# A change to a kernel

A Trainium2 kernel in raw Bass. Each change is traced through the code before it is run; then its result is given, and at the end why.

## The inputs

From the reference program:

~~~python
D_MODEL = 1024
BATCH = 1
SEQ = 1024
DEPTH = 2
DEC_BATCH = 8
DEC_SEQ = 1
PAST_LEN = 256
PAGE_SIZE = 128
N_MIXERS = 2
N_A_LAYERS = (DEPTH + 1) // 2
N_B_LAYERS = DEPTH // 2
WINDOWS = (128, 512, 2048)
DILATIONS = (1, 4, 16)
N_GROUPS = 3
A_HEADS = 8
A_HEAD_DIM = 64
A_BLOCK = 128
R_HEADS = 4
R_QK_DIM = D_MODEL // R_HEADS
R_V_DIM = 2 * R_QK_DIM
R_CHUNK = 128
FFN_HIDDEN = ((8 * D_MODEL + 3 * 256 - 1) // (3 * 256)) * 256
ROPE_THETA = 10000.0
EPS = 1e-6
kernel_name = "dilated_window_retention_hybrid_step"
_drawn_inputs = setup_inputs
def setup_inputs(seed: int = 0) -> dict:
    key = jax.random.key(seed)
    ks = jax.random.split(key, 24)
    f32 = jnp.float32
    def nrm(k, shape, scale):
        return scale * jax.random.normal(k, shape, f32)
    a_width = A_HEADS * A_HEAD_DIM
    r_in = R_HEADS * (2 * R_QK_DIM + 2 * R_V_DIM)
    return {
        "x_prompt": nrm(ks[0], (BATCH, SEQ, D_MODEL), 1.0),
        "x_sample": nrm(ks[1], (DEC_BATCH, DEC_SEQ, D_MODEL), 1.0),
        "cache_kv_g0": nrm(ks[2], (N_A_LAYERS, DEC_BATCH, min(WINDOWS[0], PAST_LEN), 2, A_HEADS, A_HEAD_DIM), 1.0),
        "cache_kv_g1": nrm(ks[3], (N_A_LAYERS, DEC_BATCH, min(WINDOWS[1], PAST_LEN), 2, A_HEADS, A_HEAD_DIM), 1.0),
        "cache_kv_g2": nrm(ks[4], (N_A_LAYERS, DEC_BATCH, min(WINDOWS[2], PAST_LEN), 2, A_HEADS, A_HEAD_DIM), 1.0),
        "state_retention": nrm(ks[5], (N_B_LAYERS, DEC_BATCH, R_HEADS, R_QK_DIM, R_V_DIM), 1.0),
        "mix_norm": 1.0 + nrm(ks[6], (DEPTH, D_MODEL), 0.1),
        "ffn_norm": 1.0 + nrm(ks[7], (DEPTH, D_MODEL), 0.1),
        "a_w_qkv": nrm(ks[8], (N_A_LAYERS, D_MODEL, N_GROUPS * 3 * a_width), D_MODEL ** -0.5),
        "a_q_norm": 1.0 + nrm(ks[9], (N_A_LAYERS, N_GROUPS, A_HEAD_DIM), 0.1),
        "a_k_norm": 1.0 + nrm(ks[10], (N_A_LAYERS, N_GROUPS, A_HEAD_DIM), 0.1),
        "a_w_o": nrm(ks[11], (N_A_LAYERS, a_width, D_MODEL), a_width ** -0.5),
        "r_w_in": nrm(ks[12], (N_B_LAYERS, D_MODEL, r_in), D_MODEL ** -0.5),
        "r_out_norm": 1.0 + nrm(ks[13], (N_B_LAYERS, R_HEADS, R_V_DIM), 0.1),
        "r_w_o": nrm(ks[14], (N_B_LAYERS, R_HEADS * R_V_DIM, D_MODEL), (R_HEADS * R_V_DIM) ** -0.5),
        "f_w_gate": nrm(ks[15], (DEPTH, D_MODEL, FFN_HIDDEN), D_MODEL ** -0.5),
        "f_w_up": nrm(ks[16], (DEPTH, D_MODEL, FFN_HIDDEN), D_MODEL ** -0.5),
        "f_w_down": nrm(ks[17], (DEPTH, FFN_HIDDEN, D_MODEL), FFN_HIDDEN ** -0.5),
    }
def setup_inputs(seed=0):
    import zlib
    import numpy as np
    out = dict(_drawn_inputs(seed))
    spreads = {}
    factors = {'a_q_norm': 2.956}
    for name, (base, spread) in spreads.items():
        noise = np.random.default_rng([zlib.crc32(name.encode()), seed]).standard_normal(out[name].shape)
        drawn = base * np.exp(spread * noise) if base else spread * noise
        out[name] = __import__('jax').numpy.asarray(drawn.astype(out[name].dtype))
    for name, factor in factors.items():
        out[name] = (out[name] * factor).astype(out[name].dtype)
    return out
~~~

## The kernel

This version passes the check below. Parts that the changes do not touch are left out, as marked.

~~~python
from contextlib import ExitStack
import concourse.bass as bass
from concourse import mybir
F32 = mybir.dt.float32
F32R = mybir.dt.float32r
ALU = mybir.AluOpType
ACT = mybir.ActivationFunctionType
AX = mybir.AxisListType
P = 128
D = 1024
KC = D // P
NS, NP = 8, 1024
T = NS + NP
# ... lines 14 to 18 left out
G, H, DH = 3, 8, 64
AW = H * DH
# ... lines 21 to 25 left out
SLOTS = 3
CS = 3
RS = 4
# ... lines 29 to 54 left out
C_ORDER = (2, 3, 4, 5, 6, 7, 0, 1)
# ... lines 56 to 75 left out
def trunk(nc, x, w, c, kv_cache, state_in, y, kv_p, kv_s, ret_p, ret_s, scratch):
    qkv_dram, acc_dram, q_dram, k_dram, v_dram, g_dram = scratch
    ctx = ExitStack()
    def sb(name, shape, dt=F32, scope=None):
        return (scope or ctx).enter_context(nc.sbuf_tensor(name, shape, dt))
# ... lines 81 to 119 left out
    B = ExitStack()
# ... lines 121 to 123 left out
    B = ExitStack()
    rw = sb("rw", [P, RW, 2 * TS], scope=B)
    un = sb("un", [P, 4, TS], scope=B)
    xs2 = sb("xs2", [P, KC, NS], scope=B)
    B.close()
# ... lines 129 to 134 left out
    A = ExitStack()
    hH = sb("hH", [P, KC, T], F32R, A)
    hL = sb("hL", [P, KC, T], F32R, A)
    B = ExitStack()
    xs0 = sb("xs0", [P, KC, NS], scope=B)
    B.close()
# ... lines 141 to 144 left out
    A = ExitStack()
    bS = sb("bS", [P, 2, NS, H], scope=A)
    bl = sb("bl", [NS * H, 4], scope=A)
    B = ExitStack()
    bK = sb("bK", [P, 2, 2, AW], scope=B)
    bQ = sb("bQ", [P, 2, 2, AW], scope=B)
# ... lines 151 to 153 left out
    qkv = sb("qkv", [P, QS, 3, AW], scope=B2)
    aq = sb("aq", [P, 4, P], scope=B2)
    ak = sb("ak", [P, 2, 4, P], scope=B2)
    sc = sb("sc", [P, 2, H, 2 * P], scope=B2)
    pt = sb("pt", [P, H, 2, P], scope=B2)
    al = sb("al", [P, 2, H, DH + 2], scope=B2)
    B2.close()
    B2 = ExitStack()
    cb = sb("cb", [P, CS, G, H, DH + 2], scope=B2)
    cw = sb("cw", [P, 2, G, H], scope=B2)
    cm = sb("cm", [P, 4, H], scope=B2)
    cp = sb("cp", [P, AW], scope=B2)
    bV = sb("bV", [P, NS, 2, AW], scope=B2)
    B2.close()
    B.close()
    B = ExitStack()
# ... lines 170 to 178 stand in the diff
    kd = sb("kd", [P, 2, 2, P], scope=A)
    qd = sb("qd", [P, 2, 2, P], scope=A)
    sT = sb("sT", [P, 2, P], scope=A)
    state = sb("state", [P, 2, RV], scope=A)
    rsq = sb("rsq", [P, 4, P], scope=A)
    rr = sb("rr", [P, 2, P], scope=A)
# ... lines 185 to 195 left out
    head_tables = sb("head_tables", [P, 2 * P + 1 + 2 * NP // P], scope=A)
# ... lines 197 to 204 left out
    decay = head_tables[:, 2 * P:2 * P + 1 + 2 * NP // P]
    g1 = decay[:, 0:1]
    kdec = [decay[:, 1 + ch:2 + ch] for ch in range(NP // P)]
    grow = [decay[:, 9 + ch:10 + ch] for ch in range(NP // P)]
    top.close()
    ps = ctx.enter_context(nc.psum_tensor("ps", [P, 8, 512], F32))
# ... lines 211 to 218 left out
    table_loaded = sem("table_loaded")
# ... lines 220 to 238 left out
    cb_loaded = [sem(f"cb_loaded{b}") for b in range(CS)]
    c_max, c_step, cm_done, cw_exp, co_ready, co_turned, o_hi, o_lo = (sem(n) for n in ("c_max", "c_step", "cm_done", "cw_exp", "co_ready", "co_turned", "o_hi", "o_lo"))
# ... lines 241 to 243 left out
    b_scored, b_turned, b_step, b_exp, b_pturned, b_masked, b_pv, b_diag, b_out = (
        sem(n) for n in ("b_scored", "b_turned", "b_step", "b_exp", "b_pturned", "b_masked", "b_pv",
# ... lines 246 to 281 left out
    with nc.Block() as block:
        @block.gpsimd
        def _(pool):
# ... lines 285 to 304 left out
            for u in range(3, U_WO + SLOTS):
                pp, part = (u - SLOTS) // 2, (u - SLOTS) % 2
# ... lines 307 to 349 left out
        def _(sp):
# ... lines 351 to 357 left out
            for r, m in enumerate(M_ORDER):
                if r >= 3:
                    sp.wait_ge(row_sum, r - 2)
                for part in ([slice(32 * j, 32 * j + 32) for j in range(4)] if m == 0 else [slice(0, P)]):
                    rows = slice(0, 32) if m == 0 else slice(tile_columns(m), tile_columns(m) + P)
                    sp.dma_start(xr[part, r % 3, :], c["x_rows"][rows, :]).then_inc(xr_loaded[r % 3], 16)
# ... lines 364 to 378 left out
            sp.wait_ge(rope_done, G * 2 * MT)
            sp.dma_start(maskP[:, :], c["maskP"]).then_inc(table_loaded, 16)
            sp.dma_start(maskD[:, :], c["maskD"]).then_inc(table_loaded, 16)
            def pieces(src, a):
                g, i = a // 8, a % 8
                if g == 0:
                    return [(slice(0, P), src[i * P:(i + 1) * P, :])]
                if g == 1:
                    return [(slice(0, P), src.rearrange("(l r) n -> r l n", r=4)[i // 2, i % 2 * P:(i % 2 + 1) * P, :])]
                by_residue = src.rearrange("(l r) n -> r l n", r=16)
                return [(slice(q * 64, (q + 1) * 64), by_residue[2 * i + q, :, :]) for q in range(2)]
            def at_load(a, tensors, loaded):
                for s in tensors:
                    for part, src in pieces(qkv_dram[a // 8, s, NS:T, :], a):
                        sp.dma_start(qkv[part, a % QS, s, :], src).then_inc(loaded[a % QS], 16)
            def cache_rows(b, s):
                cols = slice(s * AW, (s + 1) * AW)
                return ((slice(0, P), 0, kv_cache[0][b, :, cols]),
                        (slice(0, 64), 1, kv_cache[1][b, :, cols].rearrange("(l r) n -> l r n", r=4)[:, 0, :]),
                        (slice(64, 80), 1, kv_cache[2][b, :, cols].rearrange("(l r) n -> l r n", r=16)[:, 0, :]),
                        (slice(80, 83), 1, qkv_dram[:, 1 + s, b, :]))
            def sample_load(b):
                if b >= 2:
                    sp.wait_ge(b_scored, b - 1)
                for part, tl, src in cache_rows(b, 0):
                    sp.dma_start(bK[part, b % 2, tl, :], src).then_inc(b_loaded[b % 2], 16)
                for part, tl, g in ((slice(0, P), 0, 0), (slice(0, 64), 1, 1), (slice(64, 80), 1, 2)):
                    n = part.stop - part.start
                    sp.dma_start(bQ[part, b % 2, tl, :], qkv_dram[g, 0, b, :].partition_broadcast(n)).then_inc(b_loaded[b % 2], 16)
                sp.dma_start(bQ[80:83, b % 2, 1, :], qkv_dram[:, 0, b, :]).then_inc(b_loaded[b % 2], 16)
            for b in range(QB):
                sp.wait_ge(stored[b], 16 * (stores_to((G - 1) * 3 * MT, b) + 1))
# ... lines 411 to 417 left out
            for a in range(AU):
                sp.wait_ge(acc_ready, a + 1)
                for part, dst in pieces(acc_dram[a // 8], a):
                    sp.dma_start(dst, al[part, a % 2, :, :].rearrange("p h n -> p (h n)")).then_inc(acc_stored[a % 2], 16)
                if 1 <= a and a + QS - 1 < AU:
                    at_load(a + QS - 1, (2,), av_loaded)
                if a + QS < AU:
                    at_load(a + QS, (0, 1), aqk_loaded)
                if 2 <= a + 1 < NS:
                    sample_load(a + 1)
                if a == NS + 2:
                    sp.wait_ge(b_scored, NS)
                    sp.dma_start(bM[:, :, :], c["blockmask"]).then_inc(table_loaded, 16)
                    sp.dma_start(bD[:, :], c["diagmask"]).then_inc(table_loaded, 16)
                    sp.dma_start(bE[:, :], c["select"]).then_inc(table_loaded, 16)
            for k in range(2):
                sp.wait_ge(acc_stored[k], 16 + 16 * sum(AT_PIECES[k::2]))
            for m in range(NP // P):
                if m >= CS:
                    sp.wait_ge(co_ready, m - CS + 1)
                rows = slice(C_ORDER[m] * P, (C_ORDER[m] + 1) * P)
                sp.dma_start(cb[:, m % CS, :, :, :].rearrange("p g h n -> p g (h n)"),
                             acc_dram[:, rows, :].rearrange("g p n -> p g n")).then_inc(cb_loaded[m % CS], 16)
                if m >= 1:
                    for b in (range(2) if m == 1 else range(m, m + 1)):
                        for part, tl, src in cache_rows(b, 1):
                            sp.dma_start(bV[part, b, tl, :], src).then_inc(bv_loaded[b // 2], 16)
            for g in range(G):
                sp.dma_start(kv_s[g][:, 0:kv_s[g].shape[1] - 1, :], kv_cache[g][:, 1:, :]).then_inc(copied, 16)
            for g in range(G):
                n = kv_p[g].shape[0]
                for s in range(2):
                    sp.dma_start(kv_p[g][:, s, :], qkv_dram[g, 1 + s, T - n:T, :]).then_inc(copied, 16)
                    sp.dma_start(kv_s[g][:, kv_s[g].shape[1] - 1, s * AW:(s + 1) * AW], qkv_dram[g, 1 + s, 0:NS, :]).then_inc(copied, 16)
            sp.wait_ge(job_done, J_FFN0)
            sp.dma_start(cosR[:, :], c["cosR"]).then_inc(table_loaded, 16)
            sp.dma_start(sinR[:, :], c["sinR"]).then_inc(table_loaded, 16)
            sp.dma_start(ron[:, :, :], c["ron"]).then_inc(table_loaded, 16)
# ... lines 456 to 561 left out
        def _(act):
# ... lines 563 to 579 left out
            def root(n, x):
                act.wait_ge(sum_done, sum_index(n, x) + 1)
                act.activation(rt[:, T_ORDER[x], :], ps[:, sum_bank(n, x), 0:TS], ACT.Sqrt, bias=epsb, scale=1.0 / D).then_inc(root_ready, 1)
# ... lines 583 to 593 left out
            for n in range(TILES):
# ... lines 595 to 603 left out
                if pp % 3 < 2:
# ... lines 605 to 614 left out
                    if pp % 3 == 0:
                        act.activation(rq[:, k, 0:heads], ss[:, k, 0:heads], ACT.Sqrt, bias=tokn[:, 1, m:m + 1], scale=1.0).then_inc(root_q, 1)
                    else:
                        act.activation(rq[:, k, 0:heads], ss[:, k, 0:heads], ACT.Sqrt, bias=tokn[:, 0, m:m + 1], scale=1.0 / DH).then_inc(root_q, 1)
                    qk_tiles += 1
                else:
# ... lines 621 to 623 left out
                    act.activation(ot[:, n % QB, 0:heads * DH], ps[:, b, 0:heads * DH], ACT.Copy, scale=tokn[:, 2, m:m + 1]).then_inc(drained[b], 1)
                if n == MT - 1:
                    act.activation(tokn[:, 3, :], tokn[:, 0, :], ACT.Sqrt, scale=1.0 / EPS).then_inc(tok_root, 1)
            for b in range(QB):
                act.wait_ge(stored[b], 16 * (stores_to(TILES, b) + 1))
            for b in range(NB):
                act.sem_inc(drained[b], G * QKV_J // NB - len(range(b, TILES, NB)))
            def queries(f):
# ... lines 632 to 634 left out
                act.activation(aq[:, :, :], ps[:, 0, :].rearrange("p (c t) -> p c t", c=4), ACT.Copy).then_inc(aq_ready, 1)
            def exps(f, xs):
                for x in xs:
                    w_ = sc[:, f % 2, x, (0 if AT_PREV[f] else P):2 * P]
                    act.activation(w_, w_, ACT.Exp, bias=al[:, f % 2, x, DH:DH + 1],
                                   accum_out=al[:, f % 2, x, DH + 1:DH + 2]).then_inc(p_ready, 1)
            def turned_odd(a, n):
# ... lines 642 to 644 left out
                if AT_PREV[a]:
                    act.activation(pt[:, 2 * q:2 * q + 2, :, :], src, ACT.Copy).then_inc(pt_ready2, 1)
                else:
                    act.activation(pt[:, 2 * q:2 * q + 2, 1, :], src[:, :, 1, :], ACT.Copy).then_inc(pt_ready2, 1)
            act.wait_ge(table_loaded, 32)
            def exps_half(a, half):
                act.wait_ge(m_ready, 2 * a + half + 1)
                exps(a, EXP_ORDER[4 * half:4 * half + 4])
# ... lines 653 to 658 left out
                turned_odd(a, 3)
                if a + 2 < AU:
                    queries(a + 2)
                if a + 1 < AU:
                    exps_half(a + 1, 0)
                    exps_half(a + 1, 1)
# ... lines 665 to 673 stand in the diff
                    act.activation(oH[:, :, cols], ps[:, 6, :].rearrange("p (c t) -> p c t", c=4), ACT.Copy).then_inc(o_hi, 1)
            act.wait_ge(co_turned, NP // P)
            cols = slice(NS + C_ORDER[-1] * P, NS + (C_ORDER[-1] + 1) * P)
            act.activation(oH[:, :, cols], ps[:, 6, :].rearrange("p (c t) -> p c t", c=4), ACT.Copy).then_inc(o_hi, 1)
            act.wait_ge(b_out, 1)
            act.activation(oH[:, :, 0:NS], ps[:, 7, 0:4 * NS].rearrange("p (c t) -> p c t", c=4), ACT.Copy).then_inc(o_hi, 1)
# ... lines 680 to 706 left out
            def r1_head(h, first):
# ... lines 708 to 710 left out
                if first:
# ... lines 712 to 714 left out
                    act.activation(tokn[:, 3, :], ps[:, 6, 0:2 * MT].rearrange("p (m a) -> p m a", a=2)[:, :, 0], ACT.Sqrt, bias=epsb,
                                   scale=1.0 / D).then_inc(tok_root, 1)
# ... lines 717 to 730 left out
                for u in range(2):
                    unit_cut(4 + u)
                    for q in range(6):
# ... lines 734 to 736 left out
                        if first and u == 0 and q == 0:
                            act.wait_ge(table_loaded, 16 * 8)
                        act.wait_ge(silu_done, h * 12 + (u * 6 + q + 1))
                        act.activation(rw[:, n % RW, 0:TS], rw[:, n % RW, 0:TS], ACT.Copy,
                                       scale=ron[:, h, 2 * u + q % 2:2 * u + q % 2 + 1]).then_inc(gate_ready, 1)
# ... lines 742 to 744 left out
            def ro_head(h, last):
                act.wait_ge(head_loaded, h * 48 + 48)
                def y_cut(ch):
                    act.wait_ge(y_ready, h * 8 + (ch + 1))
                    act.activation(yH[:, :, NS + ch * P:NS + (ch + 1) * P], ry[:, ch % 2, :, :], ACT.Copy).then_inc(y_hi, 1)
                def z_scale(b):
                    act.wait_ge(z_loaded[b % RS], h * (32 * NS // RS) + 32 * (b // RS + 1))
                    act.activation(zS[:, b % RS, :, :], zS[:, b % RS, :, :], ACT.Copy, scale=g1).then_inc(z_scaled, 1)
                def y_root(ch):
                    act.wait_ge(rsum_done, h * 8 + (ch + 1))
                    act.activation(rr[:, ch % 2, :], ps[:, 6, 0:P], ACT.Sqrt, bias=epsb, scale=1.0 / RV).then_inc(rroot_ready, 1)
                for ch in range(8):
                    k = ch % 2
                    act.wait_ge(k_up, h * 8 + (ch + 1))
                    act.activation(kd[:, k, :, :], ps[:, 0, 0:2 * P].rearrange("p (f d) -> p f d", f=2), ACT.Copy,
                                   scale=kdec[ch]).then_inc(kd_ready, 1)
# ... lines 761 to 803 left out
        def _(pe):
# ... lines 805 to 809 left out
            def token_sums():
                for m in range(MT):
                    c0 = tile_columns(m)
                    for p0, p1 in [(0, P)] if m else [(32 * j, 32 * j + 32) for j in range(4)]:
                        mm = pe.matmul(ps[p0:p1, 6, 2 * m:2 * m + 2], acc[:, c0:c0 + p1 - p0], ones[:, 0:2], start=True, stop=True)
# ... lines 815 to 818 left out
            def passes(out, lhs, rhs, base=None):
                n = len(lhs)
                for k in range(n):
                    if base is not None:
                        pe.wait_ge(h_lo, base + k + 1)
                    for q, (a, b) in enumerate(((0, 0), (0, 1), (1, 0))):
                        mm = pe.matmul(out, lhs[k][a], rhs[k][b], start=(k == 0 and q == 0), stop=(k == n - 1 and q == 2))
# ... lines 826 to 829 left out
            def tile_part(s, part, m, b, xs):
                c0 = tile_columns(m)
                if m == 0:
                    for kc in range(part * 4, part * 4 + 4):
                        for j in range(4):
                            mm = pe.matmul(ps[32 * j:32 * j + NS, b, 0:P], xs[:, kc, :], raw[:, s, kc % 4 * AW + j * P:kc % 4 * AW + (j + 1) * P],
                                           start=(kc == 0), stop=(kc == KC - 1))
                    return mm
                for kc in range(part * 4, part * 4 + 4):
                    for q, (x_, w_) in enumerate(((hH, wH), (hH, wL), (hL, wH))):
                        mm = pe.matmul(ps[:, b, :], x_[:, kc, c0:c0 + P], w_[:, s, kc % 4 * AW:(kc % 4 + 1) * AW],
# ... lines 841 to 863 left out
            for pp in range(PAIRS):
                for a in range(3):
                    for part in range(2):
                        if a == 0:
                            unit_ready(2 * pp + part)
                        for n in range(MT * pp + 3 * a, MT * pp + 3 * a + 3):
# ... lines 870 to 874 left out
                            tile_part((2 * pp + part) % SLOTS, part, m, b, xs0).then_inc(job_done, 1)
            def turn(f):
# ... lines 877 to 880 left out
                for p in range(4):
                    mm = pe.transpose(ps[:, 1, p * P:(p + 1) * P], qkv[:, k, 1, p * P:(p + 1) * P], ident[:, :])
                mm.then_inc(k_turned, 1)
                if f:
                    pe.wait_ge(aq_ready, f)
                for p in range(4):
                    mm = pe.transpose(ps[:, 0, p * P:(p + 1) * P], qkv[:, k, 0, p * P:(p + 1) * P], ident[:, :])
                mm.then_inc(q_turned, 1)
            def scores(f):
# ... lines 890 to 893 left out
                for n, x in enumerate(HEAD_ORDER):
                    rows = slice(x // 4 * DH, (x // 4 + 1) * DH)
                    if n == 4 and f >= 2:
                        pe.wait_ge(acc_ready, f - 1)
                    for hf in ((0, 1) if AT_PREV[f] else (1,)):
                        mm = pe.matmul(ps[:, 2 + x // 2, (x % 2) * 256 + hf * P:(x % 2) * 256 + (hf + 1) * P],
                                       aq[rows, x % 4, :], ak[rows, (f + 1 + hf) % 2, x % 4, :], start=True, stop=True)
                    if n in (3, 7):
                        mm.then_inc(s_done, 1)
            def turn_p(a, n):
# ... lines 904 to 907 left out
                for x in (2 * q, 2 * q + 1):
                    for hf in ((0, 1) if AT_PREV[a] else (1,)):
                        mm = pe.transpose(ps[:, 6 + n % 2, (x % 2) * 256 + hf * P:(x % 2) * 256 + (hf + 1) * P],
                                          sc[:, a % 2, x, hf * P:(hf + 1) * P], ident[:, :])
                mm.then_inc(p_turned, 1)
            def values(a):
# ... lines 914 to 918 left out
                for n, q in enumerate(TURN_ORDER):
                    pe.wait_ge((pt_ready, pt_ready2)[n % 2], 2 * a + n // 2 + 1)
                    for x in (2 * q, 2 * q + 1):
                        hd = 2 * (x % 4) + x // 4
                        for hf in halves:
                            mm = pe.matmul(ps[:, 2, x * DH:(x + 1) * DH], pt[:, x, hf, :],
                                           qkv[:, (k - 1 + hf) % QS, 2, hd * DH:(hd + 1) * DH],
                                           start=(hf == halves[0]), stop=(hf == 1))
                mm.then_inc(pv_done, 1)
# ... lines 928 to 935 left out
                for n in range(4):
                    turn_p(a, n)
                if a + 2 < AU:
                    turn(a + 2)
                values(a)
            pe.wait_ge(b_scored, NS)
# ... lines 942 to 948 stand in the diff
                pe.wait_ge(co_ready, m + 1)
                if m:
                    pe.wait_ge(o_lo, m)
                for p in range(4):
                    mm = pe.transpose(ps[:, 6, p * P:(p + 1) * P], cp[:, p * P:(p + 1) * P], ident[:, :])
                mm.then_inc(co_turned, 1)
# ... lines 955 to 962 stand in the diff
                if n in (4, 8, 12):
                    combined(4 + n // 4)
                if n == 0:
                    pe.wait_ge(o_lo, 4)
                if n == KC:
                    pe.wait_ge(o_lo, 6)
# ... lines 969 to 975 stand in the diff
            for m in range(5):
                combined(m)
            out_projection(U_WO, J_WO, oH, oL, before=mixed, n=1)
            def ffn_turn(i, j0, u0, n=None, n_next=None):
                s0, s1 = unit_ready(u0, i, 3), (u0 + 1) % SLOTS
                j = j0
# ... lines 982 to 1008 left out
            def r1_head(h, first):
                jj = 0
                for u in (0, 1, 2, 4, 5):
                    s = unit_ready(U_R1 + u, h, 6)
                    if u == 2:
                        for a in range(3):
                            for part in range(2):
                                if a == 0 and part == 1:
                                    unit_ready(U_R1 + 3, h, 6)
                                for v in range(3 * a, 3 * a + 3):
                                    if part == 0 and v < NB:
# ... lines 1020 to 1022 left out
                                    tile_part((U_R1 + 2 + part) % SLOTS, part, M_ORDER[v], v % NB, xs2).then_inc(job_done, 1)
# ... lines 1024 to 1042 left out
            def ro_head(h, last):
                for q in range(NB):
                    pe.wait_ge(drained[q], free(J_RO + q, h, RO_J))
                def keys(ch):
# ... lines 1047 to 1050 left out
                    for f in range(2):
                        mm = pe.transpose(ps[:, 0, f * P:(f + 1) * P], rkT[:, c_, f, :], ident[:, :])
                    mm.then_inc(k_up, 1)
                    pe.wait_ge(sT_ready, h * 8 + (ch + 1))
                    for f in range(2):
                        mm = pe.matmul(ps[:, 1, 0:P], rkT[:, c_, f, :], rqT[:, c_, f, :], start=(f == 0), stop=(f == 1))
                    mm.then_inc(rs_done, 1)
# ... lines 1058 to 1062 left out
                def samples(b):
# ... lines 1064 to 1067 left out
                    for f in range(2):
                        for j in range(4):
                            mm = pe.matmul(ps[32 * j:32 * j + 32, 7, 0:P], zm[:, f, b, :], zS[:, b % RS, f, j * P:(j + 1) * P],
# ... lines 1071 to 1073 left out
                for ch in range(8):
# ... lines 1075 to 1086 left out
                    for f in range(2):
                        mm = pe.matmul(ps[:, 2 + f, :], kd[:, k, f, :], rv[:, chunk_slot(ch), :], start=(ch == 0), stop=True, skip_group_check=True)
                    mm.then_inc(up_done, 1)
                    pe.wait_ge(sT_ready, h * 8 + (ch + 2))
                    for e in range(4):
                        mm = pe.matmul(ps[:, 4 + k, e * P:(e + 1) * P], rv[:, chunk_slot(ch), e * P:(e + 1) * P], sT[:, k, :],
# ... lines 1093 to 1126 left out
        def _(dve):
            tt, ts, stt = dve.tensor_tensor, dve.tensor_scalar, dve.scalar_tensor_tensor
# ... lines 1129 to 1166 left out
            for n in range(TILES):
# ... lines 1168 to 1193 left out
                tt(qc[:, 0:heads, :], qn[:, 0:heads, :], ropeC[:, m:m + 1, :].broadcast_to([P, heads, DH]), ALU.mult).then_inc(rope_step, 1)
                for a in range(2):
                    tt(qs[:, 0:heads, a * 32:(a + 1) * 32], qn[:, 0:heads, (1 - a) * 32:(2 - a) * 32],
                       ropeS[:, m:m + 1, a * 32:(a + 1) * 32].broadcast_to([P, heads, 32]), ALU.mult).then_inc(rope_step, 1)
# ... lines 1198 to 1206 left out
            def masked(f, half):
                w0 = 0 if AT_PREV[f] else P
                mask = maskD[:, :] if f >= 16 else maskP[:, w0:2 * P]
                dve.wait_ge(s_done, 2 * f + half + 1)
# ... lines 1211 to 1213 left out
            def maxima(f, half):
# ... lines 1215 to 1217 left out
                dve.wait_ge(s_masked, 4 * f + 2 * half + 2)
# ... lines 1219 to 1230 left out
            def sample_scores(b):
                for tl, n, done in ((0, P, b_red), (1, 83, b_scored)):
                    dve.wait_ge(b_prod, 2 * b + tl + 1)
                    dve.tensor_reduce(bS[0:n, tl, b, :], bK[0:n, b % 2, tl, :].rearrange("p (h d) -> p h d", h=H), AX.X, ALU.add)\
                        .then_inc(done, 1)
            dve.wait_ge(table_loaded, 32)
            keys(0)
            for half in range(2):
                masked(0, half)
                maxima(0, half)
            keys(1)
            for a in range(AU):
# ... lines 1243 to 1254 left out
                dve.tensor_copy(al[:, a % 2, :, 0:DH], ps[:, 2, :].rearrange("p (x d) -> p x d", x=H)).then_inc(acc_ready, 1)
                if 1 <= a <= NS:
                    sample_scores(a - 1)
            def low_o(m):
                dve.wait_ge(o_hi, m + 1)
                cols = slice(NS + C_ORDER[m] * P, NS + (C_ORDER[m] + 1) * P)
                tt(oL[:, :, cols], ps[:, 6, :].rearrange("p (c t) -> p c t", c=4), oH[:, :, cols], ALU.subtract).then_inc(o_lo, 1)
            def weights(m):
                c_, k = m % CS, m % 2
                dve.wait_ge(cb_loaded[c_], 16 * (m // CS + 1))
                tt(cm[:, 0, :], cb[:, c_, 0, :, DH], cb[:, c_, 1, :, DH], ALU.min).then_inc(c_max, 1)
                dve.wait_ge(c_max, 3 * m + 1)
                tt(cm[:, 1, :], cm[:, 0, :], cb[:, c_, 2, :, DH], ALU.min).then_inc(c_max, 1)
                dve.wait_ge(c_max, 3 * m + 2)
# ... lines 1269 to 1275 stand in the diff
                dve.wait_ge(c_step, n + 2)
                dve.reciprocal(cm[:, 3, :], cm[:, 2, :]).then_inc(c_step, 1)
                dve.wait_ge(c_step, n + 3)
                tt(cw[:, k, :, :], cw[:, k, :, :], cm[:, 3:4, :].broadcast_to([P, G, H]), ALU.mult).then_inc(c_step, 1)
            dve.wait_ge(b_red, NS)
            dve.wait_ge(b_turned, 1)
            dve.tensor_copy(bP[:, 0:211], ps[0:64, 3, 0:211]).then_inc(b_step, 1)
            dve.wait_ge(b_step, 1)
# ... lines 1284 to 1289 stand in the diff
                tt(bT[0:n, tl, :, :], ps[0:n, 4, tl * 64:(tl + 1) * 64].rearrange("p (a c) -> p a c", a=1).broadcast_to([n, NS, 64]),
                   bM[0:n, :, :], ALU.mult).then_inc(b_masked, 1)
            def combine(m):
                c_, k = m % CS, m % 2
# ... lines 1294 to 1310 stand in the diff
            def out_drain(j0, n, i=0, per_j=0):
                x, d = n // KC, n % KC
                t, j = T_ORDER[x], j0 + n
                dve.wait_ge(job_done, i * per_j + (j + 1))
                tt(xT[:, d, tok(t)], ps[:, j % NB, 0:TS], xT[:, d, tok(t)], ALU.add).then_inc(drained[j % NB], 1)
            def last_drains(n, u0, j0):
                for q in range(KC):
# ... lines 1318 to 1328 left out
            for m, drains in ((5, range(2)), (6, range(2, 6)), (7, range(6, 8))):
                for n in drains:
                    out_drain(J_WO, n)
                combine(m)
            low_o(NP // P - 1)
            for n in range(KC, KC + 4):
# ... lines 1335 to 1341 stand in the diff
            tt(oL[:, :, 0:NS], ps[:, 7, 0:4 * NS].rearrange("p (c t) -> p c t", c=4), oH[:, :, 0:NS], ALU.subtract).then_inc(o_lo, 1)
            for n in range(KC + 6, 2 * KC):
                out_drain(J_WO, n)
            last_drains(1, U_WO, J_WO)
            def ffn_turn(i, j0, u0, n=None, n_next=None, last=False):
                cut_lo(u0 + 2, i, 3)
                h0 = 6 * FG * (j0 == J_FFN1)
                def hidden(p):
# ... lines 1350 to 1353 left out
                    tt(ur[:, p % 3, :], ur[:, p % 3, :], gt[:, p % 3, :], ALU.mult).then_inc(us_ready, 1)
# ... lines 1355 to 1357 left out
                    tt(hidL[:, f, tok(t)], ur[:, p % 3, :], hidH[:, f, tok(t)], ALU.subtract).then_inc(hid_ready, 1)
                for p in range(6):
# ... lines 1360 to 1369 left out
                    tt(gt[:, p % 3, :], ps[:, jg % NB, 0:TS], rt[:, t, :], ALU.mult).then_inc(drained[jg % NB], 1)
                    dve.wait_ge(job_done, i * FFN_J + (ju + 1))
                    tt(ur[:, p % 3, :], ps[:, ju % NB, 0:TS], rt[:, t, :], ALU.mult).then_inc(drained[ju % NB], 1)
# ... lines 1373 to 1376 left out
                for x, t in enumerate(T_ORDER):
                    for d in range(KC):
# ... lines 1379 to 1381 left out
                        tt(xT[:, d, tok(t)], ps[:, j % NB, 0:TS], xT[:, d, tok(t)], ALU.add).then_inc(drained[j % NB], 1)
# ... lines 1383 to 1389 left out
            def r1_head(h, first):
                n = 0
                for u, scale in ((0, 1.0), (1, RQ ** -0.5)):
                    cut_lo(U_R1 + u + 2, h, 6)
                    for x, t in enumerate(T_ORDER):
# ... lines 1395 to 1399 left out
                        if first and u == 0:
                            recip(2, x)
                            dve.wait_ge(table_loaded, 16 * 8)
                            tt(cosR[:, tok(t)], cosR[:, tok(t)], rt[:, t, :], ALU.mult).then_inc(turned_scaled, 1)
                            tt(sinR[:, tok(t)], sinR[:, tok(t)], rt[:, t, :], ALU.mult).then_inc(turned_scaled, 1)
# ... lines 1405 to 1411 left out
                        stt(out=un[:, 0, :], in0=x1, scalar=scale, in1=cosR[:, tok(t)], op0=ALU.mult, op1=ALU.mult).then_inc(rrope_step, 1)
                        stt(out=un[:, 1, :], in0=x2, scalar=scale, in1=sinR[:, tok(t)], op0=ALU.mult, op1=ALU.mult).then_inc(rrope_step, 1)
                        stt(out=un[:, 2, :], in0=x2, scalar=scale, in1=cosR[:, tok(t)], op0=ALU.mult, op1=ALU.mult).then_inc(drained[b2], 1)
                        stt(out=un[:, 3, :], in0=x1, scalar=scale, in1=sinR[:, tok(t)], op0=ALU.mult, op1=ALU.mult).then_inc(drained[b1], 1)
                        dve.wait_ge(rstored[n % RW], r_stored(h, n))
                        dve.wait_ge(rrope_step, steps + 2)
                        tt(rw[:, n % RW, 0:TS], un[:, 0, :], un[:, 1, :], ALU.subtract).then_inc(rrope_step, 1)
# ... lines 1419 to 1421 left out
                        tt(rw[:, n % RW, TS:2 * TS], un[:, 2, :], un[:, 3, :], ALU.add).then_inc(rrope_done, 1)
# ... lines 1423 to 1441 left out
            def ro_head(h, last):
# ... lines 1443 to 1466 left out
                for ch in range(8):
# ... lines 1468 to 1472 left out
                    if ch == 0:
                        dve.wait_ge(zqg_loaded, h * 48 + 48)
                        dve.wait_ge(table_loaded, 16 * 10)
                        for f in range(2):
                            for r in range(4):
                                mm = tt(zm[:, f, :, r * NS:(r + 1) * NS], zq[:, 0, f, :].rearrange("p (a b) -> p b a", a=1).broadcast_to([P, NS, NS]),
# ... lines 1479 to 1532 left out
        for tiles in OUT_TILES:
# ... lines 1534 to 1540 left out
        for half in range(2):
# ... lines 1542 to 1557 left out
def tables():
    import numpy as np
    f = np.float32
    def angles(pos, half):
        inv = (10000.0 ** (-np.arange(half, dtype=f) / f(half)).astype(np.float64)).astype(f)
        ang = (pos.astype(f)[:, None] * inv[None, :]).astype(f).astype(np.float64)
        return np.cos(ang).astype(f), np.sin(ang).astype(f)
    pos = np.concatenate([np.full(NS, 256), np.arange(NP)])
    out = {}
    cos, sin = angles(pos, DH // 2)
    cols = np.stack([np.arange(P) % 32] + [tile_columns(m) + np.arange(P) for m in range(1, MT)], 1)
    out["ropeC"] = np.concatenate([cos[cols], cos[cols]], -1)
    out["ropeS"] = np.concatenate([-sin[cols], sin[cols]], -1)
    cos, sin = angles(pos, RQ // 2)
    out["cosR"], out["sinR"] = cos.T, sin.T
    i = np.arange(P)
    ok_self = i[None, :] <= i[:, None]
    out["maskP"] = np.where(np.concatenate([i[None, :] >= i[:, None], ok_self], 1), 0.0, -1e38)
    out["maskD"] = np.where(ok_self & (i[None, :] // 64 == i[:, None] // 64), 0.0, -1e38)
    out["ident"] = np.eye(P)
    lg = np.log1p(-np.exp2(-5.0 - np.arange(RH))).astype(f).astype(np.float64)
    out["small"] = np.broadcast_to([EPS, 64 * EPS], (P, 2))
    chunks = np.arange(NP // P)
# ... lines 1581 to 1583 left out
    decay[:, :, 9:] = np.exp(P * (chunks + 1.0) * lg[:, None])[:, None]
    out["decay"] = decay
    rel = (i[None, None, :] - i[None, :, None]).astype(np.float64)
    out["dmask"] = np.where(rel >= 0, np.exp(np.maximum(rel, 0) * lg[:, None, None]), 0.0)
    out["qdec"] = np.broadcast_to(np.exp((i + 1.0)[None, :] * lg[:, None])[:, None], (RH, P, P))
    out["eye"] = np.broadcast_to(np.stack([np.eye(NS)] + 3 * [np.zeros((NS, NS))], 1)[None], (P, NS, 4, NS))
# ... lines 1590 to 1597 stand in the diff
           r_w_in, r_out_norm, r_w_o, f_w_gate, f_w_up, f_w_down):
    import numpy as np
    import concourse.bacc as bacc
    from concourse.bass_utils import run_bass_kernel_spmd
    nc = bacc.Bacc("TRN2", target_bir_lowering=False, num_devices=1, dynamic_dma_scratch_size=8192)
    arrays = {}
# ... lines 1604 to 1612 left out
    x = np.concatenate([np.asarray(x_sample)[:, 0], np.asarray(x_prompt)[0]], 0)
# ... lines 1614 to 1616 left out
    norms = np.stack([np.asarray(a)[i] for i in range(2) for a in (mix_norm, ffn_norm)])
    c["x_rows"] = given("x_rows", x)
    c["gains"] = given("gains", chunked(norms))
    qk = np.stack([np.asarray(a_q_norm)[0], np.asarray(a_k_norm)[0]], 1).reshape(2 * G, DH)
    c["qkg"] = given("qkg", np.broadcast_to(qk[None], (P, 2 * G, DH)))
    c["ron"] = given("ron", np.asarray(r_out_norm)[0].reshape(RH, 4, P).transpose(2, 0, 1))
    caches = [np.asarray(a)[0] for a in (cache_kv_g0, cache_kv_g1, cache_kv_g2)]
    kv_cache = [given(f"cache{g}", a.reshape(NS, -1, 2 * AW)) for g, a in enumerate(caches)]
# ... lines 1625 to 1627 left out
    kv_p = [result(f"kv_p{g}", (keep[g], 2, AW)) for g in range(G)]
    kv_s = [result(f"kv_s{g}", (NS, a.shape[1], 2 * AW)) for g, a in enumerate(caches)]
    ret_p = result("ret_p", (RH, RQ, RV))
    ret_s = result("ret_s", (NS, RH, RQ, RV))
    scratch = (kept("qkv_rows", (G, 3, T, AW)), kept("acc_rows", (G, NP, H * (DH + 2))), kept("q_cols", (RH, P, 2, T)),
# ... lines 1633 to 1635 left out
    rows = r["y"].transpose(1, 0, 2).reshape(D, T).T
    out = [rows[NS:][None], rows[:NS][:, None]]
    for g in range(G):
        out.append(r[f"kv_p{g}"].reshape(1, 1, keep[g], 2, H, DH))
        out.append(r[f"kv_s{g}"].reshape(1, NS, -1, 2, H, DH))
# ... lines 1641 to 1643 left out
~~~

## The check

Each version is built for the chip and then run in the instruction-level simulator with its race detector on. The run must end, and the outputs must be finite and agree with the reference within bounds. A version can fail by a data race, a semaphore race, a deadlock, NaN or inf, wrong values, a read of memory that it has not written, or a refusal by the build. The simulator fills memory that was never written with NaN and refuses most reads of bytes that still belong to an earlier tile.

## Change 1, to the kernel above

~~~diff
--- before.py
+++ after.py
@@ -170,9 +170,9 @@
     bP = sb("bP", [NS * H, 2 * P], scope=B)
     bM = sb("bM", [P, NS, NS * H], scope=B)
     bT = sb("bT", [P, 2, NS, NS * H], scope=B)
-    bD = sb("bD", [NS * H, AW], scope=B)
-    bE = sb("bE", [NS * H, NS], scope=B)
-    bA = sb("bA", [NS * H, AW], scope=B)
+    bD = sb("bD", [P, AW // 2], scope=B)
+    bE = sb("bE", [P, NS], scope=B)
+    bA = sb("bA", [P, AW // 2], scope=B)
     B.close()
     A.close()
     A = ExitStack()
@@ -665,9 +665,18 @@
             act.wait_ge(b_step, 2)
             act.activation(bP[:, 0:211], bP[:, 0:211], ACT.Exp, bias=bl[:, 0:1], accum_out=bl[:, 1:2]).then_inc(b_exp, 1)
             cut_hi(U_WO + 2, J_WO)
-            for m in range(NP // P):
+            def tile_exp(m):
                 act.wait_ge(c_max, 3 * m + 3)
                 act.activation(cw[:, m % 2, :, :], cw[:, m % 2, :, :], ACT.Exp).then_inc(cw_exp, 1)
+            tile_exp(0)
+            for m in range(NP // P):
+                act.wait_ge(c_step, 4 * m + 4)
+                for hh in range(H):
+                    part = cb[:, m % CS, 2, hh, 0:DH]
+                    mult = act.activation(part, part, ACT.Copy, scale=cw[:, m % 2, 2, hh:hh + 1])
+                mult.then_inc(cw_exp, 1)
+                if m + 1 < NP // P:
+                    tile_exp(m + 1)
                 if m:
                     act.wait_ge(co_turned, m)
                     cols = slice(NS + C_ORDER[m - 1] * P, NS + (C_ORDER[m - 1] + 1) * P)
@@ -942,7 +951,7 @@
             pe.wait_ge(acc_ready, AU)
             pe.transpose(ps[0:64, 3, 0:P], bS[:, 0, :, :].rearrange("p b h -> p (b h)"), ident[:, :])
             pe.transpose(ps[0:64, 3, P:P + 83], bS[0:83, 1, :, :].rearrange("p b h -> p (b h)"), ident[0:83, 0:83]).then_inc(b_turned, 1)
-            pe.wait_ge(b_exp, 1)
+            pe.wait_ge(b_step, 4)
             pe.transpose(ps[:, 4, 0:64], bP[:, 0:P], ident[0:64, 0:64])
             pe.transpose(ps[0:83, 4, 64:128], bP[:, P:P + 83], ident[0:64, 0:64]).then_inc(b_pturned, 1)
             def combined(m):
@@ -955,8 +964,10 @@
                 if m == 0:
                     pe.wait_ge(b_masked, 2)
                 pe.wait_ge(bv_loaded[m // 2], 16 * 8)
-                pe.matmul(ps[0:64, 7, :], bT[:, 0, m, :], bV[:, m, 0, :], start=(m == 0), stop=False)
-                mm = pe.matmul(ps[0:64, 7, :], bT[0:83, 1, m, :], bV[0:83, m, 1, :], start=False, stop=(m == NS - 1))
+                for rows, tl in ((slice(0, P), 0), (slice(0, 83), 1)):
+                    for half in range(2):
+                        mm = pe.matmul(ps[64 * half:64 * half + 64, 7, 0:AW // 2], bT[rows, tl, m, :], bV[rows, m, tl, half * (AW // 2):(half + 1) * (AW // 2)],
+                                       start=(m == 0 and tl == 0), stop=(m == NS - 1 and tl == 1))
                 if m == NS - 1:
                     mm.then_inc(b_pv, 1)
             def mixed(n):
@@ -969,7 +980,8 @@
                 if n == 14:
                     pe.wait_ge(b_diag, 1)
                     for p in range(4):
-                        mm = pe.matmul(ps[:, 7, p * NS:(p + 1) * NS], bA[:, p * P:(p + 1) * P], bE[:, :], start=True, stop=True)
+                        half = slice(p // 2 * 64, p // 2 * 64 + 64)
+                        mm = pe.matmul(ps[:, 7, p * NS:(p + 1) * NS], bA[half, p % 2 * P:(p % 2 + 1) * P], bE[half, :], start=True, stop=True)
                     mm.then_inc(b_out, 1)
                 if n == 2 * KC:
                     pe.wait_ge(o_lo, NP // P + 1)
@@ -1269,7 +1281,7 @@
                 tt(cw[:, k, :, :], cm[:, 1:2, :].broadcast_to([P, G, H]), cb[:, c_, :, :, DH], ALU.subtract).then_inc(c_max, 1)
             def normed_weights(m):
                 c_, k, n = m % CS, m % 2, 4 * m
-                dve.wait_ge(cw_exp, m + 1)
+                dve.wait_ge(cw_exp, 2 * m + 1)
                 tt(cb[:, c_, :, :, DH], cw[:, k, :, :], cb[:, c_, :, :, DH + 1], ALU.mult).then_inc(c_step, 1)
                 dve.wait_ge(c_step, n + 1)
                 dve.tensor_reduce(cm[:, 2, :], cb[:, c_, :, :, DH].rearrange("p g h -> p h g"), AX.X, ALU.add).then_inc(c_step, 1)
@@ -1284,6 +1296,8 @@
             dve.tensor_reduce(bl[:, 0:1], bP[:, 0:211], AX.X, ALU.max, negate=True).then_inc(b_step, 1)
             dve.wait_ge(b_exp, 1)
             dve.reciprocal(bl[:, 2:3], bl[:, 1:2]).then_inc(b_step, 1)
+            dve.wait_ge(b_step, 3)
+            ts(bP[:, 0:211], bP[:, 0:211], bl[:, 2:3], None, ALU.mult).then_inc(b_step, 1)
             dve.wait_ge(b_pturned, 1)
             dve.wait_ge(table_loaded, 16 * 5)
             for tl, n in ((0, P), (1, 83)):
@@ -1294,17 +1308,18 @@
                 if m + 1 < NP // P:
                     weights(m + 1)
                 dve.wait_ge(c_step, 4 * m + 4)
-                for g in range(G):
+                for g in range(2):
                     tt(cb[:, c_, g, :, 0:DH], cb[:, c_, g, :, 0:DH],
                        cw[:, k, g, :].rearrange("p (h a) -> p h a", a=1).broadcast_to([P, H, DH]), ALU.mult)\
                         .then_inc(cm_done, 1)
                 if m + 1 < NP // P:
                     normed_weights(m + 1)
-                dve.wait_ge(cm_done, 4 * m + 3)
+                dve.wait_ge(cm_done, 3 * m + 2)
                 tt(cb[:, c_, 0, :, 0:DH], cb[:, c_, 0, :, 0:DH], cb[:, c_, 1, :, 0:DH], ALU.add).then_inc(cm_done, 1)
-                dve.wait_ge(cm_done, 4 * m + 4)
+                dve.wait_ge(cm_done, 3 * m + 3)
                 if m:
                     low_o(m - 1)
+                dve.wait_ge(cw_exp, 2 * m + 2)
                 tt(cp[:, :].rearrange("p (hp par d) -> p par hp d", hp=4, par=2),
                    cb[:, c_, 0, :, 0:DH].rearrange("p (par hp) d -> p par hp d", par=2),
                    cb[:, c_, 2, :, 0:DH].rearrange("p (par hp) d -> p par hp d", par=2), ALU.add).then_inc(co_ready, 1)
@@ -1335,7 +1350,7 @@
                 out_drain(J_WO, n)
             dve.wait_ge(b_pv, 1)
             dve.wait_ge(b_step, 3)
-            stt(out=bA[:, :], in0=ps[0:64, 7, :], scalar=bl[:, 2:3], in1=bD[:, :], op0=ALU.mult, op1=ALU.mult).then_inc(b_diag, 1)
+            tt(bA[:, :], ps[:, 7, 0:AW // 2], bD[:, :], ALU.mult).then_inc(b_diag, 1)
             for n in range(KC + 4, KC + 6):
                 out_drain(J_WO, n)
             dve.wait_ge(o_hi, NP // P + 1)
@@ -1590,8 +1605,9 @@
     out["gsel"] = i[:, None] % 32 == i[None, :] % 32
     b, h = np.arange(NS * H) // H, np.arange(NS * H) % H
     out["blockmask"] = np.broadcast_to((b[None, :] == np.arange(NS)[:, None])[None], (P, NS, NS * H))
-    out["diagmask"] = h[:, None] == np.arange(AW)[None, :] // DH
-    out["select"] = b[:, None] == np.arange(NS)[None, :]
+    diagonal = h[:, None] == np.arange(AW)[None, :] // DH
+    out["diagmask"] = np.concatenate([diagonal[:, :AW // 2], diagonal[:, AW // 2:]], 0)
+    out["select"] = np.concatenate([b[:, None] == np.arange(NS)[None, :]] * 2, 0)
     return {k: np.ascontiguousarray(v, dtype=f) for k, v in out.items()}
 def kernel(x_prompt, x_sample, cache_kv_g0, cache_kv_g1, cache_kv_g2, state_retention,
            mix_norm, ffn_norm, a_w_qkv, a_q_norm, a_k_norm, a_w_o,
~~~

### Trace

1. Hunks in order.
- `bD`, `bA` become [P, 256] and `bE` becomes [P, 8].
- ACT gains `tile_exp` and eight Copy-scalings of `cb[.., 2, hh, 0:DH]` per tile, so `cw_exp` steps twice per tile.
- PE waits `b_step` 4 before the `bP` transposes.
- The P·V product into bank 7 splits into partitions 0-63 and 64-127, 256 columns each.
- The `b_out` matmuls take K=64 halves of `bA` and `bE`.
- DVE `normed_weights` waits `cw_exp` 2m+1.
- DVE scales `bP` itself.
- `combine` multiplies only g=0,1 and its `cm_done` waits are renumbered.
- The `bA` write becomes a `tt` over 128 partitions.
- The host tables `diagmask` and `select` are restacked.

2. Space and stale bytes. `bD` falls from 2048 to 1024 bytes per partition and `bA` likewise, so the scope shrinks. `bP`+`bM`+`bT` take 1024+2048+4096 = 7168 bytes, so `bD`, `bE`, `bA` lie at 7168 to 9248, inside the 16384 bytes of `bK` and `bQ`. Partitions 64-127 are new there. The loads follow `sp.wait_ge(b_scored, NS)`, which covers all partitions of the last score reads. The full-height `bD` and `bE` loads match (128, 256) and (128, 8) from the concatenations.

3. `cw_exp` counts. ACT: `tile_exp(0)` gives 1, the m=0 scaling gives 2, `tile_exp(1)` gives 3. For m=3 scaling gives 8 and `tile_exp(4)` gives 9. For m=7 scaling gives 16, with no further exp. DVE waits 2m+1 for exp m (1, 7, 15) and 2m+2 for scaling m (2, 8, 16). The counts match. One engine increments in order, so no other increment can meet these waits.

4. Does ACT read the final weight? `c_step` rises four times per `normed_weights`, the fourth being the multiply into `cw`. ACT waits 4m+4. That also implies `cb_loaded`, since DVE waited for it first. `part` covers columns 0:DH, group 2; DVE writes column DH and groups 0,1, so the concurrent accesses are disjoint. The scale is a [P, 1] pointer of head `hh`, the same index order as the removed broadcast.

5. Can `cw` or `cb` be overwritten too early? `weights(m+1)` writes slot (m+1)%2, last read by ACT scaling m-1. DVE already passed `dve.wait_ge(cw_exp, 2 * m + 2)` of tile m-1, the value 2m. The `cb` reload waits `co_ready`, raised by the `tt` that follows that same wait. Both reuses are ordered.

6. `cm_done`: two multiplies plus one add make 3 per tile. The waits are 3m+2 and 3m+3: 2,3 at m=0; 11,12 at m=3; 23,24 at m=7. They are exact. The final read of group 2 has its own `cw_exp` wait.

7. Deadlock question. ACT iteration m now needs `weights(m+1)` before giving `o_hi` m. DVE runs `weights(m+1)` first in `combine(m)`, then `normed_weights(m+1)`, which needs only scaling m and exp m+1. `low_o(m-1)` needs `o_hi` m, which ACT gives once `co_turned` m arrives from PE's `combined(m-1)`. At m=5 the PE's `combined(5)` at n=4 needs `o_lo` 5 and `co_ready` 6, both from `combine(5)` after drains 0 and 1, whose jobs precede n=4. At m=7 ACT has no `tile_exp`; `co_turned` 7 comes from `combined(6)` at n=8. No cycle appears. The first calls of `weights(0)` and `normed_weights(0)` are left out.

8. `bP` chain. DVE copy is 1, max is 2; ACT exp waits 2 and raises `b_exp`; reciprocal is 3, `ts` waits 3 and gives 4; PE waits 4. DVE issues `ts` before `dve.wait_ge(b_pturned, 1)`. All read-after-write pairs carry a semaphore. Dividing rows of [64, 211] by the row sum before the transpose equals the old scaling at `bA`.

9. P·V matmuls. For m=0, tl=0, half 0 starts at partitions 0-63 and half 1 at 64-127, both with start. The Trainium skill's PSUM page says a start clears the bank only on the quadrants written, so half 1's start leaves half 0's bits. At tl=1 both accumulate; m=7, tl=1 stops both. Every operand begins at partition 0, so the two are different column tiles of the same rows, which may share a bank. Bank 7's earlier readers are behind `pe.wait_ge(acc_ready, AU)`.

10. Masking. Partition 64·half + (b,h), column c, stands for head column 256·half + c. The restacked `diagmask` has exactly that layout. `tt(bA[:, :], ps[:, 7, 0:AW // 2], bD[:, :])` has one PSUM and one SBUF input, is legal, and follows `b_pv` 1. The PE write after it waits `b_diag` 1.

11. The `b_out` matmuls by hand. p=0 and 1 read `bA[0:64]`, `bE[0:64]`; p=2 and 3 read `bA[64:128]`, `bE[64:128]`. Values are right: p=2 takes columns 0-127 of the upper half, which are head columns 256-383. The outputs are `ps[:, 7, 0:8]`, `8:16`, `16:24`, `24:32`, all 128 partitions of bank 7. K is 64, so p=1 sits on row tile 0 and p=2 on row tile 64. They are issued back to back with no wait.

12. Does program order close that pair? The Trainium skill's TensorE page says matmuls on different row groups run concurrently, starting about 4 ns apart, and complete in order. The PSUM page says different row tiles may not access the same bank at the same time, that software must synchronise them, and that such writes into one bank × quadrant raise a collision, or give silently wrong sums at 1-2 columns. Here each has 8 columns, in all four quadrants. In-order completion does not keep the writes apart. The old code used K=64 from partition 0 for all four, a single row tile.

13. Comparison inside the kernel: `scores` also uses rows 0:64 and 64:128, but its output is bank 2 + x//2, so x=0..3 (lower rows) use banks 2,3 and x=4..7 (upper rows) use 4,5. Row tiles never share a bank there, so it gives no cover to the new pair.

14. Weighing. Semaphores, slots, tables and arithmetic all close. The remaining fault is p=1 against p=2 in `b_out`: two row tiles writing bank 7 with nothing between them, on every schedule. Whether the detector tracks conflicts within TensorE is the uncertainty. The forecast is a PSUM bank conflict at `ps[:, 7, p * NS:(p + 1) * NS]`.

Verdict before the run: it fails with a data race (chance of passing: 36 in 100).

### Result

The version failed with a data race.

~~~text
PsumBankConflict: PSUM bank conflict (core 0): PE WRITE(ps) and the earlier PE WRITE(ps) both use PSUM bank 7, partitions 0-31, and nothing orders them: the earlier instruction is PE instruction #3286 and engine PE is only synchronized with PE instructions through #3260. PSUM collision: two Tensor Engine matmuls from different row tiles (stationary operands at SBUF partitions 0 and 64, tiling mode 64x128) write the same PSUM bank quadrant (partitions 0-127 and 0-127) without ordering. The PE array runs different row tiles of one tiling mode concurrently; on trn2 this is NRT error 1004 (PSUM_COLLISION) at 4 or more fp32 columns per matmul and silently wrong sums at 1-2 columns.
Prior Instruction I-8318 :  PE Matmult out=[dt.float32@ps_set+3592:[[4096, 128], [1, 8]]] in=[dt.float32@bE_set:[[8, 64], [1, 8]], dt.float32@bA_set+128:[[256, 64], [1, 128]]] start_tensor_calc=True stop_tensor_calc=True tile_size=(64, 128) tile_position=(0, 0) 
Current Instruction I-8319 :  PE Matmult out=[dt.float32@ps_set+3600:[[4096, 128], [1, 8]]] in=[dt.float32@bE_set+512:[[8, 64], [1, 8]], dt.float32@bA_set+16384:[[256, 64], [1, 128]]] start_tensor_calc=True stop_tensor_calc=True tile_size=(64, 128) tile_position=(64, 0) 
~~~

## Trying a fix

Steps 11 and 12 found it: earlier I-8318, PE #3286, writes column 3592 (p=1) from row tile 0; I-8319 writes 3600 (p=2) from row tile 64. The repair can make p=2 wait for p=1's completion; `b_out` can carry it, with ACT then waiting for 2.

~~~diff
--- before.py
+++ after.py
@@ -685,5 +685,5 @@
             cols = slice(NS + C_ORDER[-1] * P, NS + (C_ORDER[-1] + 1) * P)
             act.activation(oH[:, :, cols], ps[:, 6, :].rearrange("p (c t) -> p c t", c=4), ACT.Copy).then_inc(o_hi, 1)
-            act.wait_ge(b_out, 1)
+            act.wait_ge(b_out, 2)
             act.activation(oH[:, :, 0:NS], ps[:, 7, 0:4 * NS].rearrange("p (c t) -> p c t", c=4), ACT.Copy).then_inc(o_hi, 1)
             def out_norm(n, u0, j0):
@@ -981,4 +981,7 @@
                     pe.wait_ge(b_diag, 1)
                     for p in range(4):
+                        if p == 2:
+                            mm.then_inc(b_out, 1)
+                            pe.wait_ge(b_out, 1)
                         half = slice(p // 2 * 64, p // 2 * 64 + 64)
                         mm = pe.matmul(ps[:, 7, p * NS:(p + 1) * NS], bA[half, p % 2 * P:(p % 2 + 1) * P], bE[half, :], start=True, stop=True)
~~~

The increment sits on p=1's matmul, so the wait orders both lower-row-tile writes before p=2 and p=3. The second `b_out` increment follows the PE wait, and ACT waits for 2 before its copy, which also holds back the DVE subtraction through `o_hi`. No deadlock arises, since p=1 depends on nothing after the wait. The remaining risk is a left-out use of `b_out` or a later fault that the bank conflict hid. Chance of passing: 88 in 100.

The patched version passed the check.

The pass confirms that the wait between p=1 and p=2 removes the conflict, that `act.wait_ge(b_out, 2)` agrees with the new count, and that no later fault was hidden; the patched version was not run on a chip. The patch cures the fault. It gives up the overlap of the two row tiles in `b_out` and keeps the rest of the change. Writing p=2 and 3 to another bank, if one is free at that point, would also keep the row tiles apart, but the ACT copy and the DVE subtraction would then have to read both banks.

## Why change 1 failed

The Trainium skill's PSUM page gives the rule: different row tiles may not access one bank at the same time, and software must order them. Disjoint columns do not help. A chip would meet the fault too: the page gives error 1004 at 4 or more fp32 columns per matmul, and here there are 8. Before the change all four matmuls contracted partitions 0-63, a single row tile, so queue order was enough.

The trace in hindsight. The forecast of the trace was right. Step 12 decided it, with the operands and columns that step 11 had listed, and step 14 named the pair. The result settles step 14's doubt whether the detector follows conflicts within TensorE. It does. The patched version's pass supports the closings of steps 3 to 10, whose code it keeps, in the simulator only. Step 7 rested partly on left-out lines, the first calls of `weights(0)` and `normed_weights(0)`, and said so.

To carry over. When a change moves some matmul operands to another start partition with K of 64 or less, list each matmul's row tile beside its PSUM bank and quadrants. Two row tiles of one tiling mode that meet in one bank × quadrant need a wait or an explicit drain between them even where their columns are disjoint.
